# A change to a kernel

A Trainium2 kernel in raw Bass. Each change is traced through the code before it is run; then its result is given, and at the end why.

## The inputs

From the reference program:

~~~python
D_MODEL = 1024
BATCH = 1
SEQ = 512
DEPTH = 2
N_MIXERS = 2
N_A_LAYERS = (DEPTH + 1) // 2
N_B_LAYERS = DEPTH // 2
RMS_EPS = 1e-6
LRU_WIDTH = D_MODEL
LRU_HEADS = 4
LRU_BLOCK = LRU_WIDTH // LRU_HEADS
CONV_WIDTH = 4
LRU_C = 8.0
RWKV_HEAD = 64
RWKV_HEADS = D_MODEL // RWKV_HEAD
DECAY_LORA = 64
AAA_LORA = 64
GATE_LORA = 128
RWKV_GN_EPS = 64e-5
MEM_LEN = 256
MEM_HEADS = 4
MEM_HEAD_DIM = D_MODEL // MEM_HEADS
D_FF = 4 * D_MODEL
DEPTH_2 = 1
N_MEM = 256
EPS = 1e-6
HEAD_DIM = 64
DIL_PATTERNS = ((128, 1), (512, 4), (2048, 16))
N_GROUPS = len(DIL_PATTERNS)
ATTN_SLOTS = 4
ATTN_HEADS = N_GROUPS * ATTN_SLOTS
ATTN_WIDTH = ATTN_HEADS * HEAD_DIM
ATTN_OUT = ATTN_SLOTS * HEAD_DIM
ROT_DIM = HEAD_DIM // 4
ROPE_THETA = 500000.0
CONV_WIDTH_2 = 768
CONV_K = 3
MEM_HEAD_DIM_2 = 128
MEM_WIDTH = MEM_HEADS * MEM_HEAD_DIM_2
N_BRANCH = 3
IN_COLS = sum(IN_SIZES)
IN_SPLITS = tuple(int(c) for c in np.cumsum(IN_SIZES)[:-1])
N_EXPERT_GROUPS = 4
EXPERTS_PER_GROUP = 8
def setup_inputs(seed=0):
    out = dict(first_inputs(seed))
    for name, value in second_inputs(seed + 1).items():
        if name != "x":
            out[name + "_2"] = value
    return out
def setup_inputs(seed=0):
    import zlib
    import numpy as np
    out = dict(_drawn_inputs(seed))
    spreads = {}
    factors = {'a_gate_b': 7.372,
     'b_w1': 8.0,
     'b_w2': 8.0,
     'b_gn_b': 8.0,
     'g_mem_2': 8.0,
     'g_qn_attn_2': 8.0,
     'g_kn_attn_2': 8.0,
     'g_qn_mem_2': 8.0,
     'g_kn_mem_2': 8.0,
     'b_router_group_2': 33.897,
     'b_router_expert_2': 42.78,
     'g_ffn_2': 5.077}
    for name, (base, spread) in spreads.items():
        noise = np.random.default_rng([zlib.crc32(name.encode()), seed]).standard_normal(out[name].shape)
        drawn = base * np.exp(spread * noise) if base else spread * noise
        out[name] = __import__('jax').numpy.asarray(drawn.astype(out[name].dtype))
    for name, factor in factors.items():
        out[name] = (out[name] * factor).astype(out[name].dtype)
    return out
~~~

## The kernel

This version passes the check below. Parts that the changes do not touch are left out, as marked.

~~~python
from contextlib import ExitStack
import numpy as np
import concourse.bass as bass
from concourse import mybir
F32 = mybir.dt.float32
I32 = mybir.dt.int32
F32R = mybir.dt.float32r
U32 = mybir.dt.uint32
ALU = mybir.AluOpType
ACT = mybir.ActivationFunctionType
AX_X = mybir.AxisListType.X
P = 128
D = 1024
T = 512
DT = D // P
TT = T // P
M = 256
MT = M // P
# ... lines 19 to 34 left out
XPAIR = (NX + 1) // 2
NCOL = NPAIR + XPAIR
# ... lines 37 to 42 stand in the diff
    for name, n in [
        ("ln", 2 * 6 * 8), ("mem_norm", 8), ("conv_w", 32), ("conv_b", 8), ("b_in", 16),
        ("gate_b", 16), ("lam", 8), ("b_out", 8), ("mu", 48), ("w0", 8), ("a0", 8), ("k_k", 8),
# ... lines 46 to 51 left out
PCOL, NPAR = param_columns()
def const_columns():
    cols, width = {}, {}
# ... lines 55 to 63 left out
        width[region] = width.get(region, 0) + n
    return cols, width
CCOL, CWIDTH = const_columns()
def constants():
    c = {r: np.zeros((P, w), np.float32) for r, w in CWIDTH.items()}
    def put(name, a):
        region, at, n = CCOL[name]
# ... lines 71 to 99 left out
    put("first", (CAP * np.arange(32))[None].repeat(P, 0))
    put("beyond", (NE - 1.0 - np.arange(32))[None].repeat(P, 0))
    put("row", i[:, None])
    put("place", i[None].repeat(P, 0))
    put("token", i[:, None] + P * np.arange(8)[None] - NO_ROW)
# ... lines 105 to 112 stand in the diff
        kc = min(self.kt, 8)
        w = w or min(SLOT // kc, cols)
        self.kc, self.w = kc, w
        self.after = after
        self.chunks, self.tiles = [], 0
        for c0 in range(0, cols, w):
# ... lines 119 to 122 left out
        self.rows = rows
# ... lines 124 to 165 left out
def program(nc, a, out, phases, known):
    ctx = ExitStack()
    with ctx:
# ... lines 169 to 175 left out
        def mark(name, key, by=1):
            s = sem(name)
            given[GROUP.get(name, name)] += by
            assert (name, key) not in marked, (name, key)
            marked[name, key] = given[GROUP.get(name, name)]
            return s, by
        def at(name, key):
            if known is None:
                return sem(name), 1
            v = known[name, key]
            return at(*v) if isinstance(v, tuple) else (sem(name), v)
# ... lines 187 to 199 left out
        H = wide_h[:, 0, 0:DT * T].rearrange("p (k t) -> p k t", k=DT)
# ... lines 201 to 203 left out
        A, AP = both("A", [P, 7 * 8, T], 7)
# ... lines 205 to 212 left out
        LB = sb("LB", [P, 2, T])
# ... lines 214 to 231 left out
        B6 = ctx.enter_context(nc.psum_tensor("turn_bank", [P, T], F32))
        B7 = ctx.enter_context(nc.psum_tensor("stat_bank", [P, T], F32))
        flat = Wr.rearrange("p r n -> p (r n)")
        def tile(n, k=None):
            return A[:, n, :] if k is None else A[:, n:n + k, :]
        def pc(name, j=0, n=1):
            first, _ = PCOL[name]
            return par[:, first + j:first + j + n]
        def cc(name, a0=0, n=None):
            r, first, m = CCOL[name]
# ... lines 242 to 247 left out
        def high(n):
            return AP[n // 8][:, n % 8, :]
# ... lines 250 to 253 left out
        def hn_parts_attn(k):
            return HP[:, k, :], high(40 + k)
        def parts(first_high, first_low):
            return lambda k: (high(first_high + k), high(first_low + k))
        ident, ones = cc("ident"), cc("ones")
        plan = []
        def lin(*args, **kw):
# ... lines 261 to 267 stand in the diff
            lin(tag + "o", a.c_w_o[i], D, split=True)
        def mlp_plan(i, tag):
            for h in range(2):
                c = slice(h * FF // 2, (h + 1) * FF // 2)
                lin(f"{tag}up{h}", a.m_w_up[i][:, c], FF // 2, split=True, evac="dve")
                lin(f"{tag}down{h}", a.m_w_down[i][c, :], D, k=FF // 2, split=True,
                    evac=("act", "dve")[h])
        if "A" in phases:
            lin("w_u", a.a_w_in[0][:, D:2 * D], D, split=True, evac="dve")
            lin("w_y", a.a_w_in[0][:, 0:D], D, split=True, evac="dve")
# ... lines 278 to 283 stand in the diff
            lin("w1", a.b_w1[0], 64)
            lin("a1", a.b_a1[0], 64)
            lin("g1", a.b_g1[0], 128)
            lin("w2", a.b_w2[0], D, k=64)
            lin("a2", a.b_a2[0], D, k=64)
            lin("r", a.b_w_rkv[0, 0], D, split=True, evac="dve")
# ... lines 290 to 297 stand in the diff
            wi = a.w_in_2[0]
            lin("ck", a.w_mem_kv_2[0][:, 0:512], 512)
            lin("cv", a.w_mem_kv_2[0][:, 512:1024], 512, kind="row", rows=MT, w=256)
            lin("cq", wi[:, 4608:5120], 512, split=True)
            lin("qa", wi[:, 0:768], 768, split=True)
            lin("ka", wi[:, 768:1536], 768, split=True)
# ... lines 304 to 312 left out
            lin("wout2", a.w_out_2[0], D, evac="dve", split=True)
        by_name, tile0, chunk0, tiles, nchunk = {}, {}, {}, [], 0
        for L in plan:
            by_name[L.name] = L
            tile0[L.name], chunk0[L.name] = len(tiles), nchunk
            if L.kind == "gates":
# ... lines 319 to 324 stand in the diff
            if tag + "q" in by_name:
# ... lines 326 to 337 stand in the diff
            return L.dram(*c)
        def last_use(L, n):
            if L.kind == "gates":
                return L.name, 8 * n + 7
            if L.kind == "row":
                return L.name, (n + 1) * L.rows - 1
            kg, c0, ww = L.chunks[n]
# ... lines 345 to 348 left out
        for L in plan:
            run += bool(L.chunks) and not L.split
            split0[L.name] = len(split_uses)
            for n in range(len(L.chunks)):
# ... lines 353 to 355 left out
                kg, c0, ww = L.chunks[n]
# ... lines 357 to 371 left out
        for name, free in (("w_o", ("rb_kept", (2 * TT - 1, 3))), ("cx", ("masked", (NU_ - 1, 1)))):
            if name in split0:
                first = next(s for s in range(split0[name], len(split_uses)) if parts_slot[s] == 2)
# ... lines 375 to 386 left out
        def weights_high(act, upto):
            for s in range(highs[0], min(upto + 1, len(split_uses))):
                g = split_from[s][0]
                act.wait_ge(*at(f"weights_in_slot{g % RING}", g))
                if slot_before[s] is not None:
                    act.wait_ge(*at("products_done", split_uses[slot_before[s]]))
                if s in region_free:
                    act.wait_ge(*at(*region_free[s]))
                nc.scalar.activation(weight_parts(s)[0], loaded_part(s), ACT.Copy).then_inc(
# ... lines 396 to 401 left out
        def first_highs(act, name, n=2):
            weights_high(act, split0[name] + n - 1)
# ... lines 404 to 414 left out
        def high_part(act, key, dst, src, ready, **kw):
            for r in ready:
                act.wait_ge(*at(*r))
            nc.scalar.activation(dst, src, ACT.Copy, **kw).then_inc(*mark("high_part_ready", key))
        def low_part(dve, key, dst, src, hi):
            dve.wait_ge(*at("high_part_ready", key))
            nc.vector.tensor_tensor(dst, src, hi, ALU.subtract).then_inc(
                *mark("low_part_ready", key))
        def load_weights(sp, names=None):
            g = 0
            for L in plan:
                for n, c in enumerate(L.chunks):
# ... lines 427 to 435 left out
                    src = chunk_source(L, c)
# ... lines 437 to 440 left out
        def bank_for(pe, name, j):
            g = turn_of[name, j]
            if g >= 4:
                who, key = tiles[g - 4]
                pe.wait_ge(*at("products_read_by_" + who, key))
            return banks[g % 4]
# ... lines 447 to 452 left out
        def product(pe, name, rhs, ready, width=T, then=lambda t: None, **kw):
            L = by_name[name]
            if L.split:
                return split_product(pe, L, rhs, ready, then, **kw)
            j0, last_kg = 0, L.kt // L.kc - 1
            for n, (kg, c0, ww) in enumerate(L.chunks):
                w = slot_of(pe, name, n, L.kc, ww)
                for j in range(-(-ww // P)):
                    t, m = c0 // P + j, min(P, ww - j * P)
                    bank = bank_for(pe, name, t) if kg == 0 else psum_of(name, t)
                    for k in range(L.kc):
                        kk = kg * L.kc + k
                        for r in ready(kk):
                            pe.wait_ge(*at(*r))
                        mm = pe.matmul(bank[0:m, 0:width], w[:, k, j * P:j * P + m], rhs(kk),
                                       start=(kk == 0), stop=(kk == L.kt - 1))
                    mm.then_inc(
                        *mark("products_done", (name, t) if kg == last_kg else (name, t, kg)))
                    if kg == last_kg:
                        then(t)
        def split_product(pe, L, rhs, ready, then, early=None, pair=False):
# ... lines 474 to 482 left out
            for kg, c0, ww in L.chunks:
                for j in range(ww // P):
# ... lines 485 to 490 left out
                    bank = bank_for(pe, L.name, t) if kg == 0 else psum_of(L.name, t)
# ... lines 492 to 557 left out
        def await_product(eng, name, t):
            eng.wait_ge(*at("products_done", (name, t)))
            return psum_of(name, t)
        def take_product(act, name, t, ahead=True):
            if not by_name[name].split:
                return await_product(act, name, t)
            s = split_uses.index((name, t))
            weights_high(act, s)
            weights_ahead(act, s - 1)
            act.wait_ge(*at("products_done", (name, t)))
            if ahead:
                weights_ahead(act, s)
            return psum_of(name, t)
        def weights_after(act, name, t):
            weights_ahead(act, split_uses.index((name, t)))
        def product_rows(pe, name, lhs, ready, then=lambda t: None):
            L = by_name[name]
            for n, (kg, c0, ww) in enumerate(L.chunks):
                w = slot_of(pe, name, n, L.kc, ww)
                for m in range(L.rows):
                    bank = bank_for(pe, name, n * L.rows + m)
# ... lines 579 to 583 left out
                    mm.then_inc(*mark("products_done", (name, n * L.rows + m)))
# ... lines 585 to 588 left out
        def norm_squares(act, n, src, ready, tiles_=DT, width=T, dim=D, eps=EPS):
# ... lines 590 to 592 left out
        def norm_square(act, n, t, src, ready, width=T):
# ... lines 594 to 599 left out
            nc.scalar.activation(SQ[:, t % 2, 0:width], src, ACT.Square).then_inc(
# ... lines 601 to 605 left out
        def norm_sum(pe, n, first=0, last=DT - 1, width=T):
# ... lines 607 to 614 left out
        def norm_root(act, n, tiles_=DT, width=T, dim=D, eps=EPS):
# ... lines 616 to 623 left out
            nc.scalar.activation(RS[:, 0:width], RS[:, 0:width], ACT.Exp, scale=-0.5).then_inc(
                *mark("rstd_ready", n))
        def norm_rstd(dve, n, width=T):
            dve.wait_ge(*at("rstd_ready", n))
        def norm_apply(dve, n, src, dst, gain, tiles_=DT, width=T, then=None):
            norm_rstd(dve, n, width)
            for t in range(tiles_):
                nc.vector.scalar_tensor_tensor(out=dst(t), in0=src(t), scalar=gain(t),
                                               in1=RS[:, 0:width], op0=ALU.mult, op1=ALU.mult).then_inc(
# ... lines 633 to 637 left out
        def branch_square(act, n, t, src, **kw):
# ... lines 639 to 643 left out
            nc.scalar.activation(dst, src, ACT.Square, **kw).then_inc(
# ... lines 645 to 658 left out
        def idle_products(pe, n, bank=B6):
            for _ in range(n):
                pe.matmul(bank[:, 0:3 * P], ident, con["all"][:, 0:3 * P], start=True, stop=True)
        def branch_scale(dve, n, t, src, ready):
            dve.wait_ge(*at(*ready(t)))
            nc.vector.tensor_tensor(src(t), src(t), RS[:, :], ALU.mult).then_inc(
                *mark("branch_normed", (n, t)))
        def branch_residual(dve, n, t, src):
# ... lines 667 to 677 stand in the diff
                out=high(low0 + t), in0=X[:, t, :], scalar=gain(t), in1=HP[:, t, :],
                op0=ALU.mult, op1=ALU.subtract).then_inc(*mark("low_part_ready", (n, t)))
        def early_sum(pe, n, t, square):
# ... lines 681 to 708 left out
        def gain(i, j):
            return lambda t: pc("ln", (i * 6 + j) * 8 + t)
        def xt(t):
            return X[:, t, :]
        def arena(first):
            return lambda t: A[:, first + t, :]
# ... lines 715 to 724 left out
        def x_ready(n):
            return (lambda t: [(f"loaded_x{t // 2}", 0)]) if n is None else \
                (lambda t: [("residual_ready", (n, t))])
# ... lines 728 to 730 left out
        def lru_act(act):
# ... lines 732 to 738 left out
            def projected(name, i):
                act.wait_ge(*at("products_read_by_dve", (name, i)))
# ... lines 741 to 765 left out
            for j in range(8):
# ... lines 767 to 775 left out
                if j in (5, 7):
                    take_key(act, "a0", (j - 5) // 2)
            for j in range(8):
                act.wait_ge(*at("gain_squared_ready", j))
                nc.scalar.activation(tile(40 + j), tile(40 + j), ACT.Sqrt, scale=-1.0).then_inc(
                    *mark("gain_ready", j))
# ... lines 782 to 789 stand in the diff
            for j in range(8):
                ps = take_product(act, "w_out", j, ahead=(j < 7))
                branch_square(act, "l0o", j, ps[:, :], bias=pc("b_out", j))
                nc.scalar.activation(tile(24 + j), ps[:, :], ACT.Identity, scale=gain(0, 1)(j),
# ... lines 794 to 797 left out
        def gates_pe(pe):
            for g in range(2):
# ... lines 800 to 802 left out
                for h in range(4):
                    for j in range(2):
                        t = g * 8 + h * 2 + j
                        bank = bank_for(pe, "gates", t)
# ... lines 807 to 810 left out
                        mm.then_inc(*mark("products_done", ("gates", t)))
        def lru_pe(pe):
            product(pe, "w_u", hn_parts, low_ready("l0n"), early=("l0n", arena(16)))
            product(pe, "w_y", hn_parts, low_ready("l0n"))
            gates_pe(pe)
            keys_pe(pe, "a0")
# ... lines 817 to 823 stand in the diff
            for t in range(DT):
                early_low(dve, "l0n", t, gain(0, 0), 48)
            norm_rstd(dve, "l0n")
            def scaled(name, j):
                ps = await_product(dve, name, j)
# ... lines 829 to 854 left out
            for j in range(8):
                dve.wait_ge(*at("products_read_by_act", ("gates", 8 + j)))
# ... lines 857 to 865 left out
            for j in range(8):
                th = tile(40 + j)
                dve.wait_ge(*at("gain_ready", j))
                dve.wait_ge(*at("input_ready", j))
# ... lines 870 to 875 left out
                    low_part(dve, ("gated", j - 1), high(7 + j), tile(39 + j), high(j - 1))
            low_part(dve, ("gated", 7), high(15), tile(47), high(7))
            for t in range(1, DT - 1):
                branch_add(dve, "l0o", t)
            norm_add_parts(dve, "l0o", arena(24), lambda t: ("products_read_by_act", ("w_out", t)),
                           "a0n", gain(0, 2), 40)
# ... lines 882 to 887 stand in the diff
            first = 12 if tag == "c" else 52
            v = A[:, first:first + 4, :].rearrange("p (m a) t -> p m (a t)", m=2)
            return v[:, m, c0:c0 + n]
        def memory_squares(act, tag):
            norm_squares(act, tag + "m", lambda t: memory(tag, t), lambda t: [("loaded_" + tag, 0)],
                         width=M)
# ... lines 894 to 905 stand in the diff
                *mark("products_read_by_act", (tag + "k", j)))
        def take_value(act, tag, j):
            ps = take_product(act, tag + "v", j)
# ... lines 909 to 915 stand in the diff
                if j == 0:
                    norm_root(act, tag + "n")
# ... lines 918 to 931 left out
            for j in range(8):
                ps = take_product(act, tag + "o", j, ahead=(j < 7))
                branch_square(act, tag + "x", j, ps[:, :])
                nc.scalar.activation(tile(40 + j), ps[:, :], ACT.Copy, scale=gain(i, 3)(j)).then_inc(
# ... lines 936 to 953 left out
        def turned_act(act, tag, h, dt):
            for m in range(MT):
                act.wait_ge(*at("probs_turned", (tag, h, m)))
                if h >= 2 and m == 0:
                    act.wait_ge(*at("products_done", (tag + "ov", (h - 1) * dt - 1)))
                nc.scalar.activation(turned(h, m), (B6 if m == 0 else B7)[:, :], ACT.Copy).then_inc(
                    *mark("turned_ready", (tag, h, m)))
        def mixed_act(act, tag, h, dt):
            for d in range(dt):
# ... lines 963 to 967 left out
                act.wait_ge(*at("products_done", (tag + "ov", j)))
                nc.scalar.activation(tile(24 + j), psum_of(tag + "ov", j)[:, :], ACT.Copy).then_inc(
# ... lines 970 to 992 left out
        def scores_pe(pe, tag, h, dt):
# ... lines 994 to 998 left out
            for q in range(TT):
                for d in range(dt):
                    pe.wait_ge(
                        *at(*(("products_read_by_act", ("cq", h)) if own else ("products_read_by_dve", (tag + "q", h * dt + d)))))
                    mm = pe.matmul(scores[:, q, :], tile(16 + h * dt + d)[:, q * P:(q + 1) * P],
                                   key_tile(tag, h * dt + d), start=(d == 0), stop=(d == dt - 1))
# ... lines 1005 to 1011 stand in the diff
                for q in range(TT):
                    mm = pe.transpose((B6 if m == 0 else B7)[:, q * P:(q + 1) * P],
                                      probs(h)[:, q, m * P:(m + 1) * P], ident)
                mm.then_inc(*mark("probs_turned", (tag, h, m)))
        def mix_pe(pe, tag, h, dt):
            for d in range(dt):
                j = h * dt + d
                bank = bank_for(pe, tag + "ov", j)
# ... lines 1020 to 1023 left out
                mm.then_inc(*mark("products_done", (tag + "ov", j)))
# ... lines 1025 to 1044 left out
        def attend_dve(dve, i, tag):
            norm_rstd(dve, tag + "n")
            for j in range(8):
                ps = await_product(dve, tag + "q", j)
# ... lines 1049 to 1086 left out
        def key_sum_pe(pe, j):
# ... lines 1088 to 1090 left out
            pe.matmul(B6[:, 0:M], ones, key_square_at(j), start=True, stop=True).then_inc(
# ... lines 1092 to 1115 left out
        def head_sums_pe(pe, i):
# ... lines 1117 to 1121 left out
            c0, n = head_columns(i)
# ... lines 1123 to 1129 left out
        def head_root_act(act, part):
            act.wait_ge(*at("head_summed", 3 + 6 * part))
            n = 16 if part == 0 else 48
            c0 = 0 if part == 0 else 48 * part - 32
# ... lines 1134 to 1178 left out
        def own_mix_pe(pe, h):
            bank = bank_for(pe, "cov", h)
# ... lines 1181 to 1290 left out
        def dil_scores_pe(pe, i):
# ... lines 1292 to 1299 left out
            for g in range(3):
# ... lines 1301 to 1304 left out
                c0 = 0 if g == 0 else T + (g - 1) * P
# ... lines 1306 to 1308 left out
        def dil_mix_pe(pe, i):
            s, n = UNITS[i]
            pe.wait_ge(*at("dil_normed", i))
            for f, (k0, nk) in enumerate(FILLS):
# ... lines 1313 to 1316 left out
                bank = (B6, B7)[f]
# ... lines 1318 to 1330 left out
        def dil_mask_dve(dve, i):
# ... lines 1332 to 1335 left out
            c0 = 64 + 8 * (i % 3)
# ... lines 1337 to 1347 left out
        def dil_norm_dve(dve, i):
            c0 = 64 + 8 * (i % 3)
# ... lines 1350 to 1359 left out
        def dil_exp_act(act, i):
            c0 = 64 + 8 * (i % 3)
# ... lines 1362 to 1374 left out
        NU = len(UNITS)
# ... lines 1376 to 1431 left out
        def second_pe(pe):
# ... lines 1433 to 1452 left out
            product_rows(pe, "va", lambda k, m: by_class(PLAIN[k])[:, m, :], lambda k: [],
                         then=with_rope)
# ... lines 1455 to 1701 left out
            link(dve, nc.vector.tensor_scalar(BF_, BF_, float(P), cc("row"), ALU.mult, ALU.add))
# ... lines 1703 to 1778 left out
        PAIRS = []
# ... lines 1780 to 1791 left out
        LOADS = [(kind, b, h) for kind, b in STAGES for h in range(halves(b))]
# ... lines 1793 to 1813 left out
        EXPERT_W = {"gate": a.w_gate_2[0], "up": a.w_up_2[0], "down": a.w_down_2[0]}
        def load_main(sp, key):
            kind, b, h = key
            slot_free(sp, key)
            e = 2 * PAIRS[b][1] + h
            src = EXPERT_W[kind][e].rearrange("(p k) n -> p k n", p=P)
            sp.dma_start(unit_rows(key), src).then_inc(
                *mark(f"unit_loaded{LOAD_AT[key] % RINGW}", key, 16))
        def load_extra(pool, key):
            kind, b, h = key
            slot_free(pool, key)
            x = 2 * PAIRS[b][1] + h
            src = EXPERT_W[kind].rearrange("e (p k) n -> (e p) (k n)", p=P)
# ... lines 1827 to 1959 left out
        def turned_blocks(dve, src, dst, n):
            for r in range(4):
                rows = slice(32 * r, 32 * r + 32)
# ... lines 1963 to 2061 left out
        def mlp_pe(pe, tag):
            for h in range(2):
                ahead = h and memory_ahead(tag)
                kw = {} if h else dict(early=(tag + "n", arena(40)))
                product(pe, f"{tag}up{h}", hn_parts, low_ready(tag + "n"),
                        then=sum_behind(pe, "cm", 9, width=M) if ahead else lambda t: None, **kw)
# ... lines 2068 to 2125 left out
        Y0 = 8
# ... lines 2127 to 2166 left out
        def take(act, name, dst, func, bias=None, n=8, rows=P):
            for j in range(n):
                ps = take_product(act, name, j)
                kw = {} if bias is None else {"bias": pc(bias, j)}
                nc.scalar.activation(dst(j), ps[0:rows, :], func, **kw).then_inc(
                    *mark("products_read_by_act", (name, j)))
        def rwkv_act(act, prev):
# ... lines 2174 to 2191 left out
            for j in range(8):
                act.wait_ge(*at("scanned", j))
                if j >= 2:
                    act.wait_ge(*at("products_read_by_dve", ("r", j - 2)))
# ... lines 2196 to 2204 left out
            def decays(j):
                act.wait_ge(*at("products_read_by_dve", ("r", 7)))
# ... lines 2207 to 2213 left out
                nc.scalar.activation(Pc[:, j, :], tile(48 + j)[:, CH - 1:T:CH], ACT.Copy).then_inc(
                    *mark("chunk_decay_ready", j))
            for j in range(8):
# ... lines 2217 to 2221 left out
                nc.scalar.activation(tile(KT_ + j), ps[:, :], ACT.Copy).then_inc(
# ... lines 2223 to 2228 left out
            def keep_sum(j):
# ... lines 2230 to 2233 left out
                nc.scalar.activation(SUMS_KEPT[j], S2[:, j % 2, :], ACT.Copy).then_inc(
                    *mark("bonus_kept", j))
            for j in range(8):
                ps = take_product(act, "v_", j)
                nc.scalar.activation(tile(8 + j), ps[:, :], ACT.Copy).then_inc(
# ... lines 2239 to 2259 left out
            for k in range(HALVES):
                unit_act(act, k)
# ... lines 2262 to 2270 stand in the diff
                nc.scalar.activation(tile(40 + j), ps[:, :], ACT.Copy, scale=gain(1, 1)(j)).then_inc(
                    *mark("products_read_by_act", ("w_o", j)))
            norm_root(act, "l1o")
            weights_after(act, "w_o", 7)
        def value_rows_act(act, m, g):
            act.wait_ge(*at("turned", ("v", m, g)))
            nc.scalar.activation(VR[:, m, g * 512:(g + 1) * 512], value_bank(m, g), ACT.Copy).then_inc(
# ... lines 2278 to 2289 left out
        def system_pe(pe, tl):
# ... lines 2291 to 2296 left out
            for q in range(8):
                for u in range(2):
                    bank = system_banks(b)[u].rearrange("p (l q t) -> p l q t", l=2, q=8)
# ... lines 2300 to 2305 left out
        def system_act(act, b, u):
            act.wait_ge(*at("system_done", b))
            into = system_rows[b].rearrange("p (t m) -> p m t", m=CH)
            nc.scalar.activation(into[:, 16 * u:16 * u + 16, :],
                                 system_banks(b)[u].rearrange("p (m t) -> p m t", m=16),
                                 ACT.Copy).then_inc(*mark("system_copied", (b, u)))
# ... lines 2312 to 2509 left out
        def u_part_pe(pe, k, c):
            tl, g = k // 2, k % 2
            n, rows = 4 * tl + c, chunk_rows(c)
# ... lines 2513 to 2524 left out
        def state_part_pe(pe, k, c):
            tl, g = k // 2, k % 2
            n, rows = 4 * tl + c, chunk_rows(c)
# ... lines 2528 to 2562 left out
        def u_dve(dve, k, c):
            g, rows = k % 2, chunk_rows(c)
# ... lines 2565 to 2692 left out
        def rwkv_pe(pe):
# ... lines 2694 to 2729 left out
            pe.wait_ge(*at("products_read_by_act", ("v_", 7)))
            unit_pe(pe, 0)
            for k in range(1, HALVES):
                unit_and_chunks_pe(pe, k)
            last_chunks_pe(pe)
# ... lines 2735 to 2741 stand in the diff
                pe.wait_ge(*at("kk_root", j - 1))
            for m in range(TT):
# ... lines 2744 to 2768 left out
        def value_turn_pe(pe, m, g):
# ... lines 2770 to 2777 left out
            for i in range(4):
                pe.wait_ge(*at("products_read_by_act", ("v_", 4 * g + i)))
# ... lines 2780 to 2782 left out
        def rwkv_dve(dve):
# ... lines 2784 to 2788 left out
            norm_apply(dve, "l1n", xt, shifted, gain(1, 0),
                       then=lambda t: mix_dve(dve, 0, t - 1) if t else None)
# ... lines 2791 to 2796 left out
            for j in range(8):
                dve.wait_ge(*at("products_read_by_act", ("w2", j)))
# ... lines 2799 to 2801 left out
            for j in range(8):
                ps = await_product(dve, "r", j)
# ... lines 2804 to 2816 left out
            def prepare(j):
                k, b, e = tile(KT_ + j), tile(BT_ + j), tile(48 + j)
                dve.wait_ge(*at("kk_spread", j))
                dve.wait_ge(*at("products_read_by_act", ("k_", j)))
# ... lines 2821 to 2838 left out
                def chunks(v):
# ... lines 2840 to 2842 left out
                nc.vector.tensor_tensor(chunks(into)[:, :, 1:CH], chunks(KN)[:, :, 1:CH],
                                        chunks(e)[:, :, 0:CH - 1], ALU.mult).then_inc(
# ... lines 2845 to 2867 left out
            def bonus_times_value(j):
                dve.wait_ge(*at("products_read_by_act", ("v_", j)))
# ... lines 2870 to 2891 left out
            dve.wait_ge(*at("products_done", ("v_", 7)))
# ... lines 2893 to 2915 left out
            norm_add_parts(dve, "l1o", arena(40), lambda t: ("products_read_by_act", ("w_o", t)),
                           "a1_n", gain(1, 2), 40)
        def gn_pe(pe):
            for j in range(8):
                pe.wait_ge(*at("wkv_added", HALVES - 1))
                if j >= 2:
# ... lines 2922 to 2928 stand in the diff
                if j >= 2:
# ... lines 2930 to 2937 stand in the diff
                if j >= 2:
                    act.wait_ge(*at("y_square_summed", j - 2))
                else:
                    act.wait_ge(*at("wkv_added", HALVES - 1))
                nc.scalar.activation(SQ[:, j % 2, :], tile(Y0 + j), ACT.Square).then_inc(
# ... lines 2943 to 2952 stand in the diff
                s = TMP[:, j % 2, :]
                alink(act, nc.scalar.activation(s, (B6, B7)[j % 2][:, :], ACT.Ln,
                                                scale=1.0 / HD, bias=eps_col(GN_EPS)))
# ... lines 2956 to 2961 stand in the diff
                dve.wait_ge(*at("wkv_added", HALVES - 1))
                nc.vector.scalar_tensor_tensor(out=tile(Y0 + j), in0=(B6, B7)[j % 2][:, :],
# ... lines 2964 to 2969 stand in the diff
                nc.vector.scalar_tensor_tensor(out=y, in0=y, scalar=pc("gn_g", j), in1=s,
                                               op0=ALU.mult, op1=ALU.mult).then_inc(
                    *mark("y_normed", j))
# ... lines 2973 to 2985 stand in the diff
        if "B" in phases:
            for n in ("l1n", "a1_m", "l1o", "a1_n", "a1_x", "m1n", "m1x"):
# ... lines 2988 to 3000 left out
        def _(pool):
            pool.dma_start(par[:, :], a.par).then_inc(*mark("loaded_par", 0, 16))
            pool.dma_start(con["all"][:, :], a.conall).then_inc(*mark("loaded_conall", 0, 16))
            def attention_and_mlp_pool(tag, mlp):
                for n in (tag + "q", tag + "o"):
                    split_weights(pool, n)
                if mlp == "m1" and "C" in phases:
                    split_weights(pool, mlp + "up0", SIDE)
                    pool.wait_ge(*at("squares_summed", (mlp + "n", DT - 1)))
                    pool.dma_start(half[:, 88:96, :], a.mem2T).then_inc(*mark("loaded_c", 0, 16))
                for n in ("up0", "down0", "up1", "down1"):
                    split_weights(pool, mlp + n)
            if "A" in phases:
                split_weights(pool, "w_u")
# ... lines 3015 to 3020 stand in the diff
                if "A" in phases:
                    pool.wait_ge(*at("products_done", ("m0down1", 7)))
                pool.dma_start(shared[:, 0:CWIDTH["B"]], a.conB).then_inc(
                    *mark("loaded_conB", 0, 16))
                for n in ("r", "k_", "v_"):
# ... lines 3026 to 3031 stand in the diff
                if "B" in phases:
                    pool.wait_ge(*at("products_done", ("m1down1", 7)))
                pool.dma_start(shared[:, 0:CWIDTH["C"]], a.conC).then_inc(
                    *mark("loaded_conC", 0, 16))
                if "B" not in phases:
                    pool.dma_start(half[:, 88:96, :], a.mem2T).then_inc(*mark("loaded_c", 0, 16))
# ... lines 3038 to 3050 left out
            if "D" in phases:
                third_uses = [s for s in range(len(split_uses)) if parts_slot[s] == 2]
                pool.wait_ge(*at("products_done", split_uses[third_uses[-1]]))
# ... lines 3054 to 3058 left out
        def _(act):
# ... lines 3060 to 3076 left out
            if phases[-1] == "C":
                act.wait_ge(*at("products_read_by_dve", ("wout2", 7)))
                act.dma_start(out, X[:, :, :]).then_inc(*mark("output_stored", 0, 16))
                act.wait_ge(*at("output_stored", 0))
            elif phases[-1] != "D":
                act.wait_ge(*at("residual_ready", ({"A": "m0x", "B": "m1x"}[phases[-1]], 7)))
# ... lines 3083 to 3101 left out
        def _(dve):
            if "D" in phases:
                nc.vector.memset(LB[:, :, :], 0.0).then_inc(*mark("zeros_set", 0))
# ... lines 3105 to 3152 left out
def kernel(**inputs):
# ... lines 3154 to 3157 left out
    def build(known):
        nc = bacc.Bacc("TRN2", target_bir_lowering=False, num_devices=1)
        a = SimpleNamespace(**{n: nc.dram_tensor(f"in_{n}", v.shape, mybir.dt.from_np(v.dtype),
                                                 kind="ExternalInput").ap()
# ... lines 3162 to 3172 left out
~~~

## The check

Each version is built for the chip and then run in the instruction-level simulator with its race detector on. The run must end, and the outputs must be finite and agree with the reference within bounds. A version can fail by a data race, a semaphore race, a deadlock, NaN or inf, wrong values, a read of memory that it has not written, or a refusal by the build. The simulator fills memory that was never written with NaN and refuses most reads of bytes that still belong to an earlier tile.

## Change 1, to the kernel above

~~~diff
--- before.py
+++ after.py
@@ -37,6 +37,9 @@
 NO_ROW = 65536.0
 UNIT = 8 * T
 RINGW = 8
+SUMS_BESIDE = ((0, 1), (2, 3), (4,), (5, 6), (7,), (), (), ())
+HIGHS_BESIDE = ((), (), (), (), (0, 1, 2, 3), (4, 5), (6, 7), ())
+GATES_BESIDE = ((), (0,), (1, 2), (3,), (4, 5), (6, 7), (), ())
 HW = 4608
 def param_columns():
     cols, at = {}, 0
@@ -105,8 +108,8 @@
     return c
 class Lin:
     def __init__(self, name, src, cols, k=D, kind="chan", evac="act", w=None, rows=TT,
-                 after=None, split=False):
-        self.split = split
+                 after=None, split=False, held=False):
+        self.split, self.held = split, held
         self.name, self.src, self.cols, self.kind, self.evac = name, src, cols, kind, evac
         self.kp = min(k, P)
         self.kt = k // self.kp
@@ -261,7 +264,9 @@
             plan.append(Lin(*args, **kw))
         def memory_plan(i, tag, after=None):
             lin(tag + "k", a.c_w_kv[i][:, 0:D], D, after=after)
-            lin(tag + "v", a.c_w_kv[i][:, D:2 * D], D, kind="row", rows=MT, w=256)
+            lin(tag + "v", a.c_w_kv[i][:, D:D + 512], 512, kind="row", rows=MT, w=256)
+        def late_values_plan(i, tag):
+            lin(tag + "w", a.c_w_kv[i][:, D + 512:2 * D], 512, kind="row", rows=MT, w=256, held=True)
         def attention_plan(i, tag):
             lin(tag + "q", a.c_w_q[i], D, split=True, evac="dve")
             lin(tag + "ov", None, D, kind="attn", w=D, evac="dve")
@@ -278,6 +283,7 @@
             lin("gates", None, 2 * D, kind="gates", w=D)
             memory_plan(0, "a0")
             lin("w_out", a.a_w_out[0], D, split=True)
+            late_values_plan(0, "a0")
             attention_plan(0, "a0")
             mlp_plan(0, "m0")
         if "B" in phases:
@@ -290,8 +296,9 @@
             lin("k_", a.b_w_rkv[0, 1], D, split=True)
             lin("v_", a.b_w_rkv[0, 2], D, split=True)
             memory_plan(1, "a1_", after=("wkv_done", 2 * TT - 1))
-            lin("g2", a.b_g2[0], D, k=128, evac="dve")
+            lin("g2", a.b_g2[0], D, k=128, evac="dve", held=True)
             lin("w_o", a.b_w_o[0], D, split=True)
+            late_values_plan(1, "a1_")
             attention_plan(1, "a1_")
             mlp_plan(1, "m1")
         if "C" in phases:
@@ -319,6 +326,8 @@
                 L.chunks, L.tiles = [(g, 0, 256) for g in range(2)], 16
             if L.kind == "attn":
                 L.chunks, L.tiles = [], L.cols // P
+            if L.held:
+                L.chunks = []
             tiles += [(L.evac, (L.name, j)) for j in range(L.tiles)]
             nchunk += len(L.chunks)
         for tag in ("a0", "a1_"):
@@ -326,12 +335,30 @@
                 q0 = tile0[tag + "q"]
                 late, first = tiles[q0 + 7], tiles[q0 + 8:q0 + 10]
                 tiles[q0 + 7:q0 + 10] = first + [late]
+        if "g2" in by_name:
+            first = tile0["a1_k"]
+            keys_, halves_, gates_ = (tiles[n0:n0 + n] for n0, n in
+                                      ((first, 8), (first + 8, 4), (first + 12, 8)))
+            beside = []
+            for t in range(8):
+                beside += [keys_[t]] + [gates_[j] for j in GATES_BESIDE[t]]
+            tiles[first:first + 20] = beside + halves_
         if "cov" in by_name:
             moved = tiles[tile0["cov"]:tile0["cov"] + 4]
             del tiles[tile0["cov"]:tile0["cov"] + 4]
             for h in range(4):
                 tiles.insert(tile0["qa"] + 2 * h + 5 + h, moved[h])
         turn_of = {key: g for g, (_, key) in enumerate(tiles)}
+        def held_values(tag, n):
+            first = {"a0": (20, 36), "a1_": (24, 28)}[tag][n]
+            return A[:, first:first + 4, :].rearrange("p a t -> p (a t)").rearrange(
+                "p (k n) -> p k n", k=8)
+        def load_held_values(pool, i, tag, n):
+            src = a.c_w_kv[i].rearrange("(kt p) n -> p kt n", p=P)
+            c0 = D + 512 + 256 * n
+            pool.dma_start(held_values(tag, n), src[:, :, c0:c0 + 256]).then_inc(
+                *mark(f"loaded_{tag}w{n}", 0, 16))
+        OUT_GATE = A[:, 36:38, :].rearrange("p a t -> p (a t)")
         def chunk_source(L, c):
             if L.kind == "gates":
                 return a.a_gate_w[0, c[0]].rearrange("h (kt p) j -> p (h kt) j", p=P)
@@ -667,11 +694,12 @@
             dve.wait_ge(*at("branch_normed", (n, t)))
             nc.vector.tensor_tensor(X[:, t, :], X[:, t, :], src(t), ALU.add).then_inc(
                 *mark("residual_ready", (n, t)))
-        def early_parts_act(act, n, gain, ready, square):
+        def early_parts_act(act, n, gain, ready, square, then=lambda t: None):
             for t in range(DT):
                 high_part(act, (n, t), HP[:, t, :], X[:, t, :], ready(t), scale=gain(t))
                 nc.scalar.activation(square(t), X[:, t, :], ACT.Square).then_inc(
                     *mark("squares_ready", (n, t)))
+                then(t)
         def early_low(dve, n, t, gain, low0):
             dve.wait_ge(*at("high_part_ready", (n, t)))
             nc.vector.scalar_tensor_tensor(
@@ -782,8 +810,9 @@
                 if j < 6:
                     take_key(act, "a0", j + 2)
             for j in range(8):
-                take_value(act, "a0", j)
-                if j == 6:
+                if j < 4:
+                    take_value(act, "a0", j)
+                if j == 4:
                     first_highs(act, "w_out")
                 high_part(act, ("gated", j), high(j), tile(40 + j), [("gated_ready", j)])
             act.wait_ge(*at("scaled_bias_ready", 0))
@@ -817,7 +846,8 @@
             values_pe(pe, "a0")
             product(pe, "w_out", parts(0, 8), low_ready("gated"))
             branch_sum(pe, "l0o")
-            idle_products(pe, 9)
+            late_values_pe(pe, "a0")
+            idle_products(pe, 2)
         def lru_dve(dve):
             nc.vector.tensor_tensor(small[:, 24:32], pc("b_out", 0, 8), pc("ln", 8, 8),
                                     ALU.mult).then_inc(*mark("scaled_bias_ready", 0))
@@ -882,6 +912,8 @@
         half = A.rearrange("p n (h t) -> p (n h) t", h=2)
         def memory(tag, k):
             return {"a0": H[:, k, 0:M], "a1_": half[:, 64 + k, :], "c": half[:, 88 + k, :]}[tag]
+        def late_memory(tag, k):
+            return half[:, 32 + k, :] if tag == "a0" else memory(tag, k)
         def key_tile(tag, j):
             return half[:, (108 if tag == "c" else 96) + j, :]
         def value_rows(tag, m, c0, n):
@@ -894,12 +926,29 @@
         def memory_norm(dve, tag):
             norm_apply(dve, tag + "m", lambda t: memory(tag, t), lambda t: memory(tag, t),
                        lambda t: pc("g_mem" if tag == "c" else "mem_norm", t), width=M)
-        def keys_pe(pe, tag):
+        def keys_pe(pe, tag, **kw):
             product(pe, tag + "k", lambda k: memory(tag, k),
-                    lambda k: [("normed_ready", (tag + "m", k))], width=M)
+                    lambda k: [("normed_ready", (tag + "m", k))], width=M, **kw)
         def values_pe(pe, tag, **kw):
             product_rows(pe, tag + "v", lambda k, m: memory(tag, k)[:, m * P:(m + 1) * P],
                          lambda k: [], **kw)
+        def late_values_pe(pe, tag):
+            for n in range(2):
+                pe.wait_ge(*at(f"loaded_{tag}w{n}", 0))
+                if tag == "a0":
+                    pe.wait_ge(*at("memory_copied", 0))
+                for m in range(MT):
+                    j = 2 * n + m
+                    bank = bank_for(pe, tag + "w", j)
+                    for k in range(DT):
+                        mm = pe.matmul(bank[:, 0:256], late_memory(tag, k)[:, m * P:(m + 1) * P],
+                                       held_values(tag, n)[:, k, :], start=(k == 0),
+                                       stop=(k == DT - 1))
+                    mm.then_inc(*mark("products_done", (tag + "w", j)))
+        def take_late_value(act, tag, j):
+            ps = take_product(act, tag + "w", j)
+            nc.scalar.activation(value_rows(tag, j % 2, (2 + j // 2) * 256, 256), ps[:, 0:256],
+                                 ACT.Copy).then_inc(*mark("products_read_by_act", (tag + "w", j)))
         def take_key(act, tag, j):
             ps = take_product(act, tag + "k", j)
             nc.scalar.activation(key_tile(tag, j), ps[:, 0:M], ACT.Copy).then_inc(
@@ -909,7 +958,8 @@
             nc.scalar.activation(value_rows(tag, j % 2, (j // 2) * 256, 256), ps[:, 0:256],
                                  ACT.Copy).then_inc(*mark("products_read_by_act", (tag + "v", j)))
         def attend_act(act, i, tag, prev, scale, heads, dt, g_in, g_out, own_mem):
-            early_parts_act(act, tag + "n", gain(i, 2), x_ready(prev), arena(8))
+            early_parts_act(act, tag + "n", gain(i, 2), x_ready(prev), arena(8),
+                            then=lambda t: t % 2 == 0 and take_late_value(act, tag, t // 2))
             first_highs(act, tag + "q", SIDE)
             for j in range(8):
                 take_product(act, tag + "q", j)
@@ -1005,7 +1055,7 @@
             mm.then_inc(*mark("scores_ready", (tag, h)))
         def probs_turn_pe(pe, tag, h):
             pe.wait_ge(*at("probs_normed", (tag, h)))
-            pe.wait_ge(*at("products_read_by_act", (tag + "v", by_name[tag + "v"].tiles - 1)))
+            pe.wait_ge(*at("products_read_by_act", (tag + "w", 3)))
             for m in range(MT):
                 if h:
                     pe.wait_ge(*at("turned_ready", (tag, h - 1, m)))
@@ -2262,9 +2312,10 @@
             act.wait_ge(*at("w1_ready", HALVES - 1))
             memory_squares(act, "a1_")
             gn_act(act)
-            first_highs(act, "w_o")
-            for j in range(8):
-                high_part(act, ("y", j), high(j), tile(Y0 + j), [("products_read_by_dve", ("g2", j))])
+            for j in range(4):
+                take_value(act, "a1_", j)
+                if j == 1:
+                    first_highs(act, "w_o")
             for j in range(8):
                 ps = take_product(act, "w_o", j, ahead=(j < 7))
                 branch_square(act, "l1o", j, ps[:, :])
@@ -2735,7 +2786,8 @@
             gn_pe(pe)
             product(pe, "w_o", parts(0, 8), low_ready("y"))
             branch_sum(pe, "l1o")
-            idle_products(pe, 9)
+            late_values_pe(pe, "a1_")
+            idle_products(pe, 2)
         def kk_sum_pe(pe, j):
             pe.wait_ge(*at("kk_square", j))
             if j:
@@ -2922,7 +2974,6 @@
                     pe.wait_ge(*at("y_centred", j - 2))
                 pe.matmul((B6, B7)[j % 2][:, :], cc("blk"), tile(Y0 + j), start=True,
                           stop=True).then_inc(*mark("y_summed", j))
-            keys_pe(pe, "a1_")
             def square_sum(j):
                 pe.wait_ge(*at("y_square", j))
                 pe.wait_ge(*at("y_centred", 7))
@@ -2930,8 +2981,17 @@
                     pe.wait_ge(*at("y_root", j - 2))
                 pe.matmul((B6, B7)[j % 2][:, :], cc("blk"), SQ[:, j % 2, :], start=True,
                           stop=True).then_inc(*mark("y_square_summed", j))
-            values_pe(pe, "a1_", then=square_sum)
-            product(pe, "g2", lambda k: LB[:, 1, :], lambda k: [])
+            def out_gate(j):
+                pe.wait_ge(*at("loaded_out_gate", 0))
+                pe.matmul(bank_for(pe, "g2", j)[:, :], OUT_GATE[:, j * P:(j + 1) * P], LB[:, 1, :],
+                          start=True, stop=True).then_inc(*mark("products_done", ("g2", j)))
+            def beside(t):
+                for j in SUMS_BESIDE[t]:
+                    square_sum(j)
+                for j in GATES_BESIDE[t]:
+                    out_gate(j)
+            keys_pe(pe, "a1_", then=beside)
+            values_pe(pe, "a1_")
         def gn_act(act):
             def square(j):
                 act.wait_ge(*at("y_centred", j))
@@ -2943,10 +3003,7 @@
                     *mark("y_square", j))
             square(0)
             square(1)
-            for j in range(8):
-                take_key(act, "a1_", j)
-            for j in range(8):
-                take_value(act, "a1_", j)
+            def root(j):
                 act.wait_ge(*at("y_square_summed", j))
                 if j >= 2:
                     act.wait_ge(*at("y_normed", j - 2))
@@ -2956,6 +3013,13 @@
                 nc.scalar.activation(s, s, ACT.Exp, scale=-0.5).then_inc(*mark("y_root", j))
                 if j < 6:
                     square(j + 2)
+            for t in range(8):
+                take_key(act, "a1_", t)
+                for j in SUMS_BESIDE[t]:
+                    root(j)
+                for j in HIGHS_BESIDE[t]:
+                    high_part(act, ("y", j), high(j), tile(Y0 + j),
+                              [("products_read_by_dve", ("g2", j))])
         def gn_dve(dve):
             for j in range(8):
                 dve.wait_ge(*at("y_summed", j))
@@ -2964,6 +3028,10 @@
                                                scalar=-1.0 / HD, in1=tile(Y0 + j),
                                                op0=ALU.mult, op1=ALU.add).then_inc(
                     *mark("y_centred", j))
+            def gated(j):
+                ps = await_product(dve, "g2", j)
+                nc.vector.tensor_tensor(tile(Y0 + j), ps[:, :], tile(Y0 + j), ALU.mult).then_inc(
+                    *mark("products_read_by_dve", ("g2", j)))
             for j in range(8):
                 dve.wait_ge(*at("y_root", j))
                 s, y = TMP[:, j % 2, :], tile(Y0 + j)
@@ -2973,13 +3041,12 @@
                 dve.wait_ge(*at("y_normed", j))
                 link(dve, nc.vector.scalar_tensor_tensor(out=y, in0=y, scalar=pc("gn_b", j),
                                                          in1=hn(j), op0=ALU.add, op1=ALU.add))
+                if j >= 2:
+                    gated(j - 2)
+            gated(6)
+            gated(7)
             for j in range(8):
-                ps = await_product(dve, "g2", j)
-                nc.vector.tensor_tensor(tile(Y0 + j), ps[:, :], tile(Y0 + j), ALU.mult).then_inc(
-                    *mark("products_read_by_dve", ("g2", j)))
-                if j:
-                    low_part(dve, ("y", j - 1), high(7 + j), tile(Y0 + j - 1), high(j - 1))
-            low_part(dve, ("y", 7), high(15), tile(Y0 + 7), high(7))
+                low_part(dve, ("y", j), high(8 + j), tile(Y0 + j), high(j))
         if "A" in phases:
             for n in ("l0n", "a0m", "l0o", "a0n", "a0x", "m0n", "m0x"):
                 order.append((n, DT - 1))
@@ -3015,6 +3082,13 @@
                 split_weights(pool, "w_y")
                 pool.wait_ge(*at("products_done", ("w_y", 7)))
                 pool.dma_start(H[:, :, 0:M], a.memT).then_inc(*mark("loaded_a0", 0, 16))
+                pool.wait_ge(*at("input_ready", 7))
+                pool.wait_ge(*at("normed_ready", ("a0m", DT - 1)))
+                load_held_values(pool, 0, "a0", 0)
+                nc.gpsimd.tensor_copy(half[:, 32:40, :], H[:, :, 0:M]).then_inc(
+                    *mark("memory_copied", 0))
+                pool.wait_ge(*at("gated_ready", 7))
+                load_held_values(pool, 0, "a0", 1)
                 split_weights(pool, "w_out")
                 attention_and_mlp_pool("a0", "m0")
             if "B" in phases:
@@ -3026,6 +3100,9 @@
                     split_weights(pool, n)
                 pool.wait_ge(*at("grams_done", (2 * TT - 1, 3)))
                 pool.dma_start(half[:, 64:72, :], a.memT).then_inc(*mark("loaded_a1_", 0, 16))
+                pool.dma_start(OUT_GATE, a.b_g2[0]).then_inc(*mark("loaded_out_gate", 0, 16))
+                for n in range(2):
+                    load_held_values(pool, 1, "a1_", n)
                 split_weights(pool, "w_o")
                 attention_and_mlp_pool("a1_", "m1")
             if "C" in phases:
~~~

### Trace

1. Hunks in order.
- Tables SUMS_BESIDE, HIGHS_BESIDE and GATES_BESIDE are added.
- `Lin` gains `held`. The `v` plan shrinks to 512 columns, and a held `w` plan (512 columns, 4 row tiles) follows the output projection.
- `g2` becomes held and `L.chunks = []` for held plans. The turn order of a1_k, a1_v and g2 is permuted.
- `held_values` places weights in A tiles 20-23 and 36-39 (a0), or 24-27 and 28-31 (a1_). OUT_GATE is A tiles 36-37.
- `early_parts_act` gains `then`. In a0, four values are taken, and `first_highs` moves to j == 4.
- `late_values_pe` replaces most idle products. `late_memory` is half 32-39 (tiles 16-19) for a0. `take_late_value` is added, and `probs_turn_pe` waits on `w`.
- Group-norm sums and gates now run beside the keys on PE, ACT and DVE.
- Pool gets four weight loads, the gate load and one copy.

2. Shapes. Is each new operand legal? `held_values` is 4*512 = 2048 words, viewed as 8 x 256. The source is `src[:, :, c0:c0 + 256]`, also [128, 8, 256]. OUT_GATE is [128, 1024] against `a.b_g2[0]`, which has k=128 and 1024 columns. The late product has a 128-column stationary operand and 256 moving columns into `bank[:, 0:256]`, 1 KiB of a 2 KiB bank. Each group has start at k = 0 and stop at k = 7. The Pool copy is SBUF to SBUF, so GPSIMD's lack of a PSUM port does not matter. All are legal.

3. Value columns. `take_late_value` has j = 0..3, m = j % 2 and columns (2 + j//2)*256, so 512, 512, 768, 768. `take_value` for j = 0..3 covers 0 and 256. The weight columns are D+512 and D+768. The halves are complete and disjoint.

4. Turn order of a1_. `tiles[first:first + 20]` holds 8 keys, 4 values and 8 gates. The new sequence by relative position is: 0 k0, 1 k1, 2 g0, 3 k2, 4 g1, 5 g2, 6 k3, 7 g3, 8 k4, 9 g4, 10 g5, 11 k5, 12 g6, 13 g7, 14 k6, 15 k7, 16-19 v0-v3. PE issues `then(t)` after key t, hence k0; k1, g0; k2, g1, g2; k3, g3; k4, g4, g5; k5, g6, g7; k6; k7; values. This agrees with the permutation, so `banks[g % 4]` and the wait on g-4 are consistent. The reorder of a1_q touches other positions.

5. Can PE, ACT and DVE close a cycle here?
- First trip: sums 0 and 1 need squares 0 and 1, issued before the key loop. ACT takes k0 and runs roots 0 and 1, each followed by `square(j + 2)`.
- t = 1: sum 2 needs root 0 and square 2; sum 3 likewise with root 1. g0 follows. ACT roots 2 and 3 need y_normed 0 and 1. DVE at j = 2 norms first and then runs gated(0), whose product PE has issued.
- t = 3: k3 (position 6) waits for g0 to be read, at DVE j = 2. Sum 6 needs root 4, which ACT does at t = 2. ACT root 6 needs y_normed 4, and DVE reaches it after gated(1), with g1 issued at t = 2.
- t = 4: k4 needs g1 read, at DVE j = 3. g4 needs g2 read, at DVE j = 4. ACT root 7 needs y_normed 5. Highs 0-3 need gated(3), at DVE j = 5, whose product PE issued at t = 3.
- t = 5: k5 needs g3 read. g7 needs g4 read, at DVE j = 6. Highs 4 and 5 need gated(5), at DVE j = 7 after root 7.
- Last: k6 needs g5 read; v0 and v1 need g6 and g7 read, by the trailing gated(6) and gated(7), which wait only on products already issued. Highs 6 and 7 follow k6 on ACT.
Every wait points backwards, so no cycle appears.

6. Buffers of that pipeline. TMP[j % 2] is rewritten by root j after `y_normed` j-2. SQ[j % 2] is rewritten by square(j + 2) after `y_square_summed` j. B6/B7 are rewritten by sum j after `y_root` j-2, and the first sums wait on `y_centred` 7. `low_part(dve, ("y", j), high(8 + j), tile(Y0 + j), high(j))` works in place as before and waits for the high part. The scratch buffers are guarded.

7. Does ACT read a late value before PE can make it? For a0, w0..w3 take the turns after w_out, waiting on w_out 4..7 read by ACT. PE issues them after `branch_sum`, while ACT asks for them inside a0n at t = 0, 2, 4 and 6. Those products need only the loads, `memory_copied` and free banks. q0..q3 then wait for w0..w3, and ACT's high parts do not depend on q. No cycle arises.

8. HP may share wide_h with H. Could ACT overwrite H before Pool copies it? Pool copies before `split_weights(pool, "w_out")`. The w_out products need those splits, and `residual_ready` needs the products, so the a0n high parts come after. Consecutive Pool instructions are no barrier between Q7 cores, per the Trainium skill's GPSIMD page. Each core still performs its own share in order, and an instruction's completion needs all eight. PE separately waits on `memory_copied`. The copy waits on `normed_ready` ("a0m", 7).

9. Later writers of held regions. q results go to tiles 16-23 and mixed results to 24-31. Both follow PE products issued after the late values, and TensorE completes matmuls in order. `w_o` results go to 40-47. Tiles 32-35 keep memory for a1_. In a0, w_out results occupy 24-31, which explains the different places.

10. Earlier readers of tiles 20-23, 36-39 and 16-19 (a0), and of 24-31 and 36-37 (a1_). Pool waits on `input_ready` 7, `gated_ready` 7 and `grams_done` (7, 3). The readers lie mostly in left-out lines, as does the destination in `branch_square`. The printed lines show no later user: the gating works on 40-47 and 0-15, and y on 8-15. Nothing can be concluded against the change from unseen lines.

11. `pe.wait_ge(*at("products_read_by_act", (tag + "w", 3)))`: would tag "c" reach this? No plan "cw" exists, and `known[name, key]` would then raise. `scores_pe` serves "c" through `own`, but mixing there has its own `own_mix_pe`, and the turning call for "c" is left out. The old `tiles - 1` form hints at sharing without proving it. This stays the main doubt.

12. Pool order. `gated_ready` 7 now precedes the w_out splits. Gating needs `gain_ready` and `input_ready`, not w_out, and ACT's `first_highs` needs no Pool split. No cycle results.

13. Weighing: the bank order, waits, shapes and indices close, and no fault is found in printed lines. The riskiest new access is PE's read of the copied memory in tiles 16-19 while H is reused. It is closed by `pe.wait_ge(*at("memory_copied", 0))` and by the copy preceding the w_out splits. A build error for a "cw" key ranks next, then a race over an unseen tile use. The forecast is a pass.

Verdict before the run: it passes the check (chance of passing: 66 in 100).

### Result

The version passed the check. It also gave the right result on a Trainium2 chip.

## Why change 1 passed

A near version deadlocked:

~~~text
DeadlockException: Deadlock detected!
simulate(): machine quiescent with 27 timeline(s) still parked — deadlock:
  core 0 I-12657: parked on SemWait { wait: SyncWait { sync_type: semaphore, id: 111, ant_name: Some("products_read_by_dve"), wait_mode: sem_ge_imm, wait_value: Some(83), wait_reg: None }, receive_overhead_ns: 29 }
  core 0 I-221: parked on SemWait { wait: SyncWait { sync_type: semaphore, id: 107, ant_name: Some("products_done"), wait_mode: sem_ge_imm, wait_value: Some(199), wait_reg: None }, receive_overhead_ns: 0 }
[cut]
~~~

From that version to this one:

~~~diff
--- before.py
+++ after.py
@@ -39,4 +39,5 @@
 RINGW = 8
 SUMS_BESIDE = ((0, 1), (2, 3), (4,), (5, 6), (7,), (), (), ())
+HIGHS_BESIDE = ((), (), (), (), (0, 1, 2, 3), (4, 5), (6, 7), ())
 GATES_BESIDE = ((), (0,), (1, 2), (3,), (4, 5), (6, 7), (), ())
 HW = 4608
@@ -2312,9 +2313,7 @@
             memory_squares(act, "a1_")
             gn_act(act)
-            for j in range(8):
-                high_part(act, ("y", j), high(j), tile(Y0 + j), [("products_read_by_dve", ("g2", j))])
-                if j >= 4:
-                    take_value(act, "a1_", j - 4)
-                if j == 5:
+            for j in range(4):
+                take_value(act, "a1_", j)
+                if j == 1:
                     first_highs(act, "w_o")
             for j in range(8):
@@ -3019,4 +3018,7 @@
                 for j in SUMS_BESIDE[t]:
                     root(j)
+                for j in HIGHS_BESIDE[t]:
+                    high_part(act, ("y", j), high(j), tile(Y0 + j),
+                              [("products_read_by_dve", ("g2", j))])
         def gn_dve(dve):
             for j in range(8):
@@ -3031,6 +3033,4 @@
                 nc.vector.tensor_tensor(tile(Y0 + j), ps[:, :], tile(Y0 + j), ALU.mult).then_inc(
                     *mark("products_read_by_dve", ("g2", j)))
-                if j:
-                    low_part(dve, ("y", j - 1), high(7 + j), tile(Y0 + j - 1), high(j - 1))
             for j in range(8):
                 dve.wait_ge(*at("y_root", j))
@@ -3046,5 +3046,6 @@
             gated(6)
             gated(7)
-            low_part(dve, ("y", 7), high(15), tile(Y0 + 7), high(7))
+            for j in range(8):
+                low_part(dve, ("y", j), high(8 + j), tile(Y0 + j), high(j))
         if "A" in phases:
             for n in ("l0n", "a0m", "l0o", "a0n", "a0x", "m0n", "m0x"):
~~~

The likeliest break is a cycle between ACT and DVE while group norm, keys and gates are interleaved. The code decides it: each engine takes its waits in issue order, and `low_part` waits on `high_part_ready`.

In the near version `gated(j)` carried `if j: low_part(dve, ("y", j - 1), ...)`, and ACT made the y high parts only after `gn_act`. DVE runs `gated(1)` in its j = 3 trip and then waits for high part 0. It never norms y 4. ACT at t = 3 reaches `root(6)`, which waits for `y_normed` 4, so it never leaves `gn_act` to write high part 0. PE also stops: g4, turn 9 of the block, needs g2, turn 5, read by DVE. The parked waits on `products_read_by_dve` 83 and `products_done` 199 are likely PE behind that missing read and an engine waiting for a product PE cannot issue; the message does not name the pair.

Here `gated` waits only for its product. All eight low parts stand after `gated(7)`, so no norm or gate read waits for a high part. `HIGHS_BESIDE` puts high parts 0-3 after `root(7)`, then 4-5 and 6-7, each behind gate reads DVE can reach. Moving only the low parts was not run.

The trace in hindsight. The forecast was right. Step 5 decided it: its recounted waits hold (k3 on g0, k4 on g1, g4 on g2, k6 on g5, root 6 on `y_normed` 4). 

It left a gap: the DVE low parts are not in its cycle walk, and step 6 only says that `low_part` works in place as before and waits for the high part, although their place after `gated(7)` is what the near version lacked.

The passing run settles step 11's doubt about a "cw" key. Steps 8, 10, 11 and 12 rested partly on left-out lines or guesses: HP sharing H, earlier tile readers, the turning call for "c", and `first_highs` needing no Pool split. The pass shows no race the simulator detects there.

To carry over. When work of several in-order engines is interleaved more finely, walk every added or moved wait inside helper loops, such as a low part waiting for its high part, and check that the engine supplying it can reach it without the work queued behind that wait.
